# A change to a kernel

A Trainium2 kernel in raw Bass. Each change is traced through the code before it is run; then its result is given, and at the end why.

## The inputs

From the reference program:

~~~python
D_MODEL = 2048
BATCH = 1
SEQ = 512
DEPTH = 2
ROPE_THETA = 10000.0
ROPE_DIM = 64
Q_BLOCK = 128
NORM_EPS = 1e-6
NEG_INF = -1e30
DA_HEADS = 4
DA_QK_DIM = 64
DA_V_DIM = 128
DA_WIDTH = DA_HEADS * DA_V_DIM
DA_SUBLN_EPS = 1e-5
SW_HEADS = 16
SW_KV_HEADS = 2
SW_HEAD_DIM = 64
SW_WINDOW = 128
SW_WIDTH = SW_HEADS * SW_HEAD_DIM
SW_KV_WIDTH = SW_KV_HEADS * SW_HEAD_DIM
MLA_HEADS = 4
MLA_NOPE_DIM = 128
MLA_ROPE_DIM = 64
MLA_V_DIM = 128
MLA_Q_RANK = 512
MLA_KV_RANK = 512
MLA_WIDTH = MLA_HEADS * MLA_V_DIM
D_MIX = DA_WIDTH + SW_WIDTH + MLA_WIDTH
IN_SPLITS = (
    2 * DA_HEADS * DA_QK_DIM, 2 * DA_HEADS * DA_QK_DIM, DA_WIDTH, DA_WIDTH,
    SW_WIDTH, SW_KV_WIDTH, SW_KV_WIDTH, SW_WIDTH,
    MLA_Q_RANK, MLA_KV_RANK, MLA_ROPE_DIM, MLA_WIDTH,
)
D_IN = 5952
DEPTH_2 = 1
D_MIX_2 = D_MODEL
POOL_WIDTH = D_MIX_2 // 2
SSM_WIDTH = D_MIX_2 - POOL_WIDTH
POOL_WINDOWS = (2, 4, 8, 16)
N_POOL_GROUPS = len(POOL_WINDOWS)
POOL_GROUP = POOL_WIDTH // N_POOL_GROUPS
def setup_inputs(seed=0):
    out = dict(first_inputs(seed))
    for name, value in second_inputs(seed + 1).items():
        if name != "x":
            out[name + "_2"] = value
    return out
def setup_inputs(seed=0):
    import zlib
    import numpy as np
    out = dict(_drawn_inputs(seed))
    spreads = {}
    factors = {'diff_subln_w': 2.817,
     'sink_logits': 4.522,
     'mla_q_norm_w': 8.0,
     'mla_kv_norm_w': 8.0,
     'norm_gain_2': 8.0,
     'pool_scale_2': 23.295,
     'a_re_2': 64.0,
     'a_im_2': 62.968,
     'log_dt_2': 64.0,
     'b_re_2': 64.0,
     'b_im_2': 64.0,
     'c_re_2': 64.0,
     'c_im_2': 64.0,
     'final_gain_2': 7.711,
     'p_2': 8.0,
     'w_ple_2': 8.0,
     'w_ple_gate_2': 8.0}
    for name, (base, spread) in spreads.items():
        noise = np.random.default_rng([zlib.crc32(name.encode()), seed]).standard_normal(out[name].shape)
        drawn = base * np.exp(spread * noise) if base else spread * noise
        out[name] = __import__('jax').numpy.asarray(drawn.astype(out[name].dtype))
    for name, factor in factors.items():
        out[name] = (out[name] * factor).astype(out[name].dtype)
    return out
~~~

## The kernel

This version passes the check below. Parts that the changes do not touch are left out, as marked.

~~~python
from contextlib import ExitStack
import numpy as np
import concourse.bass as bass
from concourse import mybir
F32 = mybir.dt.float32
F32R = mybir.dt.float32r
BF16 = mybir.dt.bfloat16
I32 = mybir.dt.int32
ALU = mybir.AluOpType
ACT = mybir.ActivationFunctionType
AX = mybir.AxisListType.X
P = 128
T = 512
TT = T // P
D = 2048
KT = D // P
LAYERS = 2
# ... lines 18 to 33 left out
PARAM_LAYOUT = [("pre", 32), ("post", 32), ("sub", 2), ("qn", 8), ("kvn", 8), ("gain2", 16), ("pscale", 8),
# ... lines 35 to 118 left out
        self.eng, self.sem, self.n, self.i, self.per = eng, sem, 0, None, 0
    def link(self, ins):
        ins.then_inc(self.sem, 1)
        self.n += 1
        self.eng.wait_ge(self.sem, self.n if self.i is None else self.i * self.per + self.n)
# ... lines 124 to 134 left out
def build_program(nc, x, positions, w_in, w_uq, w_ukv, w_out, p_2, w_in_2, w_pool_2, w_glu_2, w_out_2, w_ple_2,
                  w_ple_gate_2, params, ssm_params, consts, out):
    at, UNITS, ROUNDS = plan_units()
    with ExitStack() as ctx:
        def sb(name, shape, dt=F32):
            return ctx.enter_context(nc.sbuf_tensor(name, shape, dt))
        def sem(name):
            return ctx.enter_context(nc.semaphore(name))
# ... lines 143 to 146 left out
        tiles = sb("tiles", [P, KT, T])
# ... lines 148 to 156 left out
        sin_t = sb("sin_t", [P, T])
        rstd = sb("rstd", [P, T])
        cst = sb("cst", [P, CONST["end"]])
        ones = sb("ones", [P, P])
# ... lines 161 to 165 left out
        ident, perm = cst[:, 0:128], cst[:, 452:580]
# ... lines 167 to 173 left out
        gate = att[:, 6144:7168].rearrange("p (f n) -> p f n", f=2)
        tanh_g = att[:, 7168:8192].rearrange("p (f n) -> p f n", f=2)
        sq = att[:, 8192:9216].rearrange("p (f n) -> p f n", f=2)
        rstd_lat = sq[:, 1]
# ... lines 178 to 185 stand in the diff
        def C(name, i=0, n=None):
            o, w = c_at[name]
            return col[:, o + i:o + i + (n or 1)]
        b_st = att[:, 0:2048].rearrange("p (k r n) -> p k r n", k=8, r=2)
        c_st = att[:, 2048:4096].rearrange("p (k r n) -> p k r n", k=8, r=2)
        cs_sn = [(att[:, 4096:4608], att[:, 4608:5120]), (cos_t[:], sin_t[:])]
# ... lines 192 to 201 left out
        tanh_s = [cos_t, sin_t]
# ... lines 203 to 222 left out
        gemm_ps = ctx.enter_context(nc.psum_tensor("gemm_ps", [P, 2, T], F32))
        s_ps = ctx.enter_context(nc.psum_tensor("s_ps", [P, 2, T], F32))
        to_ps = ctx.enter_context(nc.psum_tensor("to_ps", [P, 4, T], F32))
        t_ps, o_ps = to_ps[:, 0:2], to_ps[:, 2:4]
        a_scores = [s_ps[:, :, :], to_ps[:, 1:3]]
        x_dram = nc.dram_tensor("x_scratch", [P, KT, T], F32).ap()
        gate_dram = nc.dram_tensor("gate_scratch", [P, KT, T], F32).ap()
        ple_dram = nc.dram_tensor("ple_scratch", [P, LAYERS, 2, 2, T], F32).ap()
# ... lines 231 to 238 left out
        ready = sem("ready")
        dve_own, act_own = sem("dve_own"), sem("act_own")
        hi_done, act_ready = sem("hi_done"), sem("act_ready")
# ... lines 242 to 247 stand in the diff
        rot_in = [sem(f"rot_in{b}") for b in range(4)]
        gate_tanh, gate_done, gate_out = sem("gate_tanh"), sem("gate_done"), sem("gate_out")
        gates_in, x_back, x_out = sem("gates_in"), sem("x_back"), [sem(f"x_out{c}") for c in range(3)]
# ... lines 251 to 276 left out
        fin_gained, pool_scaled = sem("fin_gained"), sem("pool_scaled")
        fin_in, fin_scaled, fin_out = sem("fin_in"), sem("fin_scaled"), sem("fin_out")
        NORMS = {}
# ... lines 280 to 283 left out
        NORMS = {k: i for i, k in enumerate(order)}
# ... lines 285 to 288 left out
        SSQ = {"x0": 1, "cq0": 2, "ckv0": 3, "post0": 4, "x1": 5, "cq1": 6, "ckv1": 7, "post1": 8, "x2": 9, "fin": 10}
# ... lines 290 to 293 left out
        SCALE = {"A": 64 ** -0.5, "B": 64 ** -0.5, "C": 192 ** -0.5}
# ... lines 295 to 313 left out
        POOL_LAST = (2, 3, 0, 1)
        for l in range(LAYERS):
            for key, t0 in (("bg1", 8), ("bg0", 4), ("cg", 12), ("ag", 0)):
                for r in range(2):
# ... lines 318 to 323 stand in the diff
            def slot_free(u):
                sp.wait_ge(wlo_done, u + 1)
            def load(u, slot, dst, src, inc=32):
                sp.dma_start(dst, src).then_inc(raw_in[slot], inc)
# ... lines 328 to 333 left out
            def wide_cols(key, w, col0, pairs, after=0):
                u0 = at[key][0] + 4 * after
                with sp.Fori(0, pairs) as i:
# ... lines 337 to 339 left out
            def rotate(l, br, views, first=0):
                for k, (t, sems) in enumerate(views, first):
                    n = l * ROPE_N + ROPES[br] + k
                    for s, v in sems:
                        sp.wait_ge(s, v)
                    if n >= 4:
                        sp.wait_ge(roped, n - 3)
                    for p in range(0, P, 32):
                        sp.dma_start(rot[n % 4][p:p + 32], t[p ^ 32:(p ^ 32) + 32]).then_inc(rot_in[n % 4], 16)
            for l in range(LAYERS):
# ... lines 350 to 372 left out
                if l:
                    sp.wait_ge(ssq_out, SSQ[f"x{l}"])
                rotate(l, "C", [(tiles[:, 9], [(bank_taken[0], at[("uq", l)][1] + 4)]),
                                (tiles[:, 10], [(bank_taken[1], at[("uq", l)][1] + 4)]),
                                (tiles[:, 8], [(bank_taken[1], at[("ckr", l)][1] + 2)])])
# ... lines 378 to 391 left out
                for n in range(8):
                    slot_free(u0 + n)
                    load(None, n % 4, wide_slot(w_raw, n % 4), w[:, 2 * n:2 * n + 2, A_V:A_V + 512])
                    if n in (4, 7):
                        sp.wait_ge(p_tp, l * ATT_ITEMS + 16)
# ... lines 397 to 462 left out
            sp.wait_ge(ahead_out, 32 * LAYERS)
            for f in range(2):
                sp.wait_ge(bank_taken[f], at[("wo2", 0)][1] + 9)
            for l in range(LAYERS):
                for c in range(2):
                    for f in range(2):
# ... lines 469 to 483 stand in the diff
        @block.gpsimd
        def _(pool):
            pool.nop().then_inc(wlo_done, RING)
            with pool.Fori(0, UNITS // RING) as i:
                for s in range(RING):
                    for half in range(2):
                        k = slice(2 * half, 2 * half + 2)
# ... lines 491 to 499 stand in the diff
            split_to = [0]
            def split_one(u, slot, turn):
                act.wait_ge(raw_in[slot], turn * 32 + 32)
                act.wait_ge(mm_done, u * 2 + 2)
                for k in range(0, UK, 2):
                    act.copy(w_hi[:, slot, k:k + 2], w_raw[:, slot, k:k + 2]).then_inc(whi_done, 1)
# ... lines 506 to 522 left out
            def warm(norm):
                act.wait_ge(eps_set, 1)
                act.activation(C("warm", NORMS[norm]), C("eps"), ACT.Sqrt)
            def root(norm, warmed=False):
                i, to = NORMS[norm], rstd_lat if norm[0] == "c" else rstd[:]
                if not warmed:
                    warm(norm)
# ... lines 530 to 535 stand in the diff
                act.wait_ge(bank_taken[f], gate_rounds[n] + 2)
                if n:
                    act.wait_ge(gate_done, 2 * n)
                act.activation(tanh_g[:, f], gate[:, f], ACT.Tanh, scale=0.5).then_inc(gate_tanh, 1)
# ... lines 540 to 542 left out
            def exp_step(l, br, m):
# ... lines 544 to 549 left out
                if br == "B":
                    w0 = 0 if qb else 128
                    for j in range(4):
                        v = prob[n % 3][:, j * 256 + w0:(j + 1) * 256]
                        act.activation(v, v, ACT.Exp, bias=sm[:, 4 + j:5 + j], scale=SCALE[br],
                                       accum_out=sm[:, 8 + j:9 + j])
                    act.activation(sm[:, 12:16], sm[:, 16:20], ACT.Exp).then_inc(exped, 1)
                else:
                    nk = (qb + 1) * 128
                    for c in range(2 if br == "A" else 1):
                        src = s_ps[:, n % 2, 0:nk] if br == "C" else a_scores[n % 2][:, c, 0:nk]
                        last = act.activation(prob[n % 3][:, c * 512:c * 512 + nk], src, ACT.Exp,
                                              bias=sm[:, 4 + c:5 + c], scale=SCALE[br],
                                              accum_out=sm[:, 8 + c:9 + c])
                    last.then_inc(exped, 1)
            def pt_step(l, br, m):
# ... lines 566 to 570 left out
                if br == "B":
                    v = t_ps[:, :, :].rearrange("p a (s k q) -> p (a s) k q", s=2, k=2)
                    o = prob_t[:, b, :].rearrange("p (a k q) -> p a k q", a=4, k=2)
                    if qb:
                        act.copy(prob_t[:, b, :], t_ps[:, :, :].rearrange("p a n -> p (a n)")).then_inc(p_copied, 1)
                    else:
                        act.copy(o[:, :, 1], v[:, :, 1]).then_inc(p_copied, 1)
                else:
                    nk = (qb + 1) * 128
                    act.copy(prob_t[:, b, 0:nk], t_ps[:, 0, 0:nk]).then_inc(p_copied, 1)
            def split_y(l, i):
# ... lines 582 to 587 left out
                act.activation(act_hi[:, i], tiles[:, kt], ACT.Copy, scale=0.5).then_inc(hi_done, 1)
            def qk_split(l, i):
# ... lines 590 to 592 left out
                act.copy(qk_high(ROPE_A[i]), tiles[:, ROPE_A[i]]).then_inc(qk_hi, 1)
# ... lines 594 to 659 left out
            for l in range(LAYERS):
                through(("ckv", l), 4)
                root(f"cq{l}")
                for kt in range(4):
# ... lines 664 to 666 left out
                    act.copy(sub_hi[:, kt], tiles[:, 4 + kt]).then_inc(lat_hi, 1)
                through(("uq", l), 4)
                if l == 0:
# ... lines 670 to 673 left out
                    act.activation(C("elam", 0, 4), o_ps[:, 1, 0:4], ACT.Exp).then_inc(lam_exp, 1)
                through(("bg1", l), 2)
                root(f"ckv{l}")
                for kt in range(4):
                    act.wait_ge(lat_in, 8 * l + 4 + kt + 1)
                    act.wait_ge(mm_done, unit_end(("uq", l), 4))
                    act.copy(sub_hi[:, kt], tiles[:, kt]).then_inc(lat_hi, 1)
# ... lines 681 to 701 left out
                act.activation(att[:, 2048:4096], att[:, 2048:4096], ACT.Sqrt).then_inc(sub_sqrt, 1)
# ... lines 703 to 716 left out
                if l == LAYERS - 1:
                    act.wait_ge(roped, LAYERS * ROPE_N)
                    act.dma_start(sin_t[:, 0:POLE_COLS], ssm_params[:, 0:POLE_COLS]).then_inc(poles_in, 16)
# ... lines 720 to 725 left out
                    act.activation(half_sin, ang, ACT.Sin, scale=0.5)
# ... lines 727 to 729 left out
                for i in range(4):
                    act.copy(sub_hi[:, i], gates_b[:, 4 + i]).then_inc(ahead_hi, 1)
                through(("wo", l), 31)
                warm(f"post{l}")
                for f in range(2):
                    act.wait_ge(mm_done, unit_end(("wo", l), 31) + f + 1)
# ... lines 736 to 742 stand in the diff
                        act.copy(gates_b[:, 2 + 4 * f:4 + 4 * f, 256 * c:256 * c + 256],
                                 (s_ps, t_ps)[c][:, f, :].rearrange("p (k n) -> p k n", k=2)).then_inc(ahead_taken, 1)
                ahead_take(0)
                through(("wo", l), 32)
                for kt in range(KT):
# ... lines 748 to 753 left out
                    act.wait_ge(xnew, KT * l + kt + 1)
                    act.wait_ge(mm_done, unit_end(("wo", l), 32))
                    act.activation(act_hi[:, kt], tiles[:, kt], ACT.Copy,
                                   scale=C("pre", 16 + kt) if l == 0 else C("gain2", kt)).then_inc(hi_done, 1)
# ... lines 758 to 763 left out
                if l == LAYERS - 1:
# ... lines 765 to 773 left out
            def turns(n):
# ... lines 775 to 779 left out
                for h in range(2):
                    mark = own.mark(act.activation(s[:, h * CHUNKS:(h + 1) * CHUNKS], chunk_no, ACT.Identity,
                                                   bias=C("magic", 0), scale=scol[:, 1, 2 * n + h:2 * n + h + 1]))
                own.wait(mark)
                act.activation(s, s, ACT.Identity, bias=C("magic", 1)).then_inc(turns_done, 1)
            def trig(n):
# ... lines 786 to 789 left out
                act.activation(c, c, ACT.Sin, bias=C("half_pi"), scale=-TWO_PI_SAFE).then_inc(trig_done, 1)
            def gelu_square(k):
                act.wait_ge(gelu_y, k + 1)
                own.link(act.activation(o_ps[:, k % 2], tiles[:, 8 + k], ACT.Square))
                act.activation(o_ps[:, k % 2], o_ps[:, k % 2], ACT.Identity, bias=C("gelu_1"),
                               scale=0.044715).then_inc(gelu_sq, 1)
            def gelu(k):
                act.wait_ge(gelu_in, k + 1)
                act.activation(o_ps[:, k % 2], o_ps[:, k % 2], ACT.Tanh, scale=0.7978845608028654).then_inc(gelu_tanh, 1)
            def gates_out(r):
                act.wait_ge(ssm_tp, 4)
                if r:
                    act.wait_ge(gate_out, 16 * (SPILLED * LAYERS + r))
                for f in range(2):
                    act.wait_ge(mm_done, unit_end(("sg", 0), 4 * r + 3) + f + 1)
                    act.copy(gate_raw[:, f], gemm_ps[:, f, :]).then_inc(bank_taken[f], 1)
                for f in range(2):
                    act.wait_ge(bank_taken[f], at[("sg", 0)][1] + r + 2)
                act.wait_ge(gates_in, 16 * LAYERS)
# ... lines 809 to 847 left out
            def pool_split_hi(r):
                for k in range(2):
# ... lines 850 to 852 left out
                    act.copy(sub_hi[:, 2 * (r % 2) + k], tiles[:, 2 * GROUPS[r] + k]).then_inc(pool_hi, 1)
# ... lines 854 to 856 left out
            act.wait_ge(ahead_out, 32 * LAYERS)
# ... lines 858 to 870 left out
            for k in range(8):
                act.activation(act_hi[:, k], tiles[:, 8 + k], ACT.Copy, scale=0.5).then_inc(hi_done, 1)
# ... lines 873 to 880 left out
            def split_y2(kt):
                if kt == 0:
                    act.wait_ge(y_ready, LAYERS * Y_GATED + 1)
                if kt == 8:
                    act.wait_ge(y_ready, LAYERS * Y_GATED + 2)
                    act.wait_ge(mm_done, unit_end(("glu", 0), 20))
                act.activation(act_hi[:, (kt + 8) % 16], tiles[:, kt], ACT.Copy,
                               scale=0.5 if kt < 8 else 0.25).then_inc(hi_done, 1)
            for r in range(8):
                last = glu_unit(r, 1)
                through(("glu", 0), last)
                act.wait_ge(mm_done, unit_end(("glu", 0), last) + 1)
# ... lines 893 to 896 left out
                act.activation(tanh2, gemm_ps[:, 0, :], ACT.Tanh, scale=0.5).then_inc(bank_taken[0], 1)
# ... lines 898 to 904 left out
            for kt in range(8, KT):
# ... lines 906 to 910 left out
            for k in range(2):
                act.copy(sub_hi[:, k], p_feat[:, k]).then_inc(pt_hi, 1)
            through(("wo2", 0), 34)
            act.wait_ge(mm_done, unit_end(("wo2", 0), 34))
            for kt in range(KT):
                act.wait_ge(bank_taken[kt % 2], at[("wo2", 0)][1] + kt // 2 + 2)
                act.copy(act_hi[:, kt], tiles[:, kt]).then_inc(hi_done, 1)
# ... lines 918 to 921 left out
            with act.Fori(0, 7) as i:
                u0, r0 = at[("pleg", 0)]
                for s in range(RING - 1):
                    split_one(i * RING + (u0 + RING + s), s, i + (u0 + RING) // RING)
                for f in range(2):
                    if f:
                        split_one(i * RING + (u0 + 2 * RING - 1), RING - 1, i + (u0 + RING) // RING)
# ... lines 929 to 947 stand in the diff
            tt, ts, stt = dve.tensor_tensor, dve.tensor_scalar, dve.scalar_tensor_tensor
            def round_done(key, last_unit, f):
                dve.wait_ge(mm_done, last_unit * 2 + (2 * RING + 2 * at[key][0] + f + 1))
            def take(f, dst, scale=rstd, ps=gemm_ps):
                if scale is None:
                    dve.tensor_copy(dst, gemm_ps[:, f, :]).then_inc(bank_taken[f], 1)
                else:
                    tt(dst, ps[:, f, :], scale[:], ALU.mult).then_inc(bank_taken[f], 1)
            def lo_part(version, kt, scale, place=None):
                slot = kt if place is None else place
                dve.wait_ge(hi_done, VERS[version] + slot + 1)
                if scale is None:
                    ins = tt(act_lo[:, slot], tiles[:, kt], act_hi[:, slot].bitcast(F32), ALU.subtract)
                else:
                    ins = stt(act_lo[:, slot], tiles[:, kt], scale, act_hi[:, slot].bitcast(F32), ALU.mult, ALU.subtract)
                ins.then_inc(act_ready, 1)
            def square_sum(first):
                for kt in range(4):
# ... lines 966 to 968 left out
                    else:
# ... lines 970 to 973 left out
                        else:
                            ins.then_inc(ssq_in, 1)
            def rms(norm, dst=None):
                to = rstd_lat if norm[0] == "c" else rstd[:]
# ... lines 978 to 983 stand in the diff
                own.wait(mark)
            def latent(l, which, first, gain):
                n0 = 8 * l + 4 * which
                for kt in range(5):
                    if kt < 4:
                        stt(tiles[:, first + kt], tiles[:, first + kt], C(gain, 4 * l + kt), rstd_lat,
# ... lines 990 to 1004 left out
            def gate_end(n):
                for f in range(2):
                    dve.wait_ge(gate_tanh, 2 * n + f + 1)
                    stt(gate[:, f], tanh_g[:, f], 1.0, gate[:, f], ALU.add, ALU.mult).then_inc(gate_done, 1)
# ... lines 1009 to 1032 left out
            def max_step(l, br, m):
# ... lines 1034 to 1039 left out
                if br == "B":
                    w0 = 0 if qb else 128
                    dve.wait_ge(p_tp, n - 2)
                    for j in range(4):
                        last = dve.tensor_tensor_reduce(prob[n % 3][:, 256 * j + w0:256 * j + 256],
                                                        s_ps[:, j // 2, j % 2 * 256 + w0:j % 2 * 256 + 256],
                                                        band[:, w0:256], 1.0, -3e38, ALU.add, ALU.max, sm[:, j:j + 1])
                    last.then_inc(shifted, 1)
                    dve.wait_ge(shifted, l * 16 + m + 1)
                    sink, neg_sink = (C(k, 16 * l + 4 * h, 4).rearrange("p (s a) -> p a s", s=2)
# ... lines 1050 to 1200 left out
            for l in range(LAYERS):
# ... lines 1202 to 1220 left out
                        dve.tensor_copy(C("rcol", 0, 4), t_ps[:, 0, :].rearrange("p (t n) -> p t n", t=4)[:, :, 0])\
# ... lines 1222 to 1238 left out
                rope(l, "C", [tiles[:, 9]])
# ... lines 1240 to 1246 left out
                        rope(l, "C", [tiles[:, 10], tiles[:, 8]], 1)
# ... lines 1248 to 1261 left out
                        ins = ts(tiles[:, 8 + 2 * b + t], (s_ps, o_ps)[b][:, t, :], C("rcol", 2 * b + t), None, ALU.mult)
# ... lines 1263 to 1290 left out
                for f, dst in enumerate((k_b, v_feat)):
                    round_done(("bkv", l), 3, f)
                    tt(dst, o_ps[:, f, :], rstd[:], ALU.mult).then_inc(kv_taken, 1)
# ... lines 1294 to 1302 left out
                dve.tensor_copy(v_b, o_ps[:, 0, :].rearrange("p (t n) -> p t n", t=4)).then_inc(v_in, 1)
# ... lines 1304 to 1316 left out
                for first, count in ((0, 2), (2, 2), (4, 3)):
                    with dve.Fori(0, count) as i:
# ... lines 1319 to 1326 left out
                    own.leave(count)
# ... lines 1328 to 1332 left out
                    if l == LAYERS - 1 and first == 0:
                        pole_angles()
                    elif l == LAYERS - 1 and first == 2:
                        pole_inputs()
                dve.nop().then_inc(ssq_in, 1)
# ... lines 1338 to 1344 stand in the diff
                    if kt < KT:
                        if kt >= 14:
                            dve.wait_ge(bank_taken[kt % 2], at[("wo", l)][1] + 9)
                        if kt:
                            dve.wait_ge(xnew, KT * l + kt)
                        own.link(tt(o_ps[:, 1, :], tiles[:, kt], o_ps[:, 0, :], ALU.mult))
                        stt(tiles[:, kt], o_ps[:, 1, :], C("post", 16 * l + kt), wide[:, kt],
                            ALU.mult, ALU.add).then_inc(xnew, 1)
                    if 1 <= kt <= KT:
                        dve.wait_ge(xnew, KT * l + kt)
                        lo_part(f"x{l + 1}", kt - 1, pre[kt - 1])
                    if 10 <= kt < 16:
                        dve.wait_ge(sq_done, KT * (l + 1) + kt - 1)
# ... lines 1358 to 1364 left out
                dve.wait_ge(sq_done, KT * (l + 2))
                own.link(tt(wide[:, 14], wide[:, 14], wide[:, 15], ALU.add))
                dve.nop().then_inc(ssq_in, 1)
            rms(f"x{LAYERS}")
# ... lines 1369 to 1372 left out
            for s in x_out[:2]:
                dve.wait_ge(s, 16 * LAYERS)
# ... lines 1375 to 1399 left out
            dve.wait_ge(x_out[2], 16 * LAYERS)
# ... lines 1401 to 1603 left out
            for r in range(8):
# ... lines 1605 to 1607 left out
                stt(tiles[:, 8 + r], tanh2, 1.0, gemm_ps[:, 1, :], ALU.add, ALU.mult).then_inc(bank_taken[1], 1)
# ... lines 1609 to 1622 left out
                if r == 2:
                    dve.wait_ge(wp_taken, 8)
                    dve.nop().then_inc(y_ready, 1)
# ... lines 1626 to 1630 left out
            dve.wait_ge(x_back, 16 * (LAYERS + 1))
# ... lines 1632 to 1636 left out
            def ple_take(r):
# ... lines 1638 to 1640 left out
                dve.tensor_copy(wide[:, 2 * r:2 * r + 2], (s_ps, o_ps)[r % 2][:, :, :]).then_inc(ple_taken, 1)
# ... lines 1642 to 1654 left out
            dve.wait_ge(ahead_back, 16 * 4 * LAYERS)
            own.link(dve.memset(cos_t[:], 0.0))
            for f in range(2):
                dve.nop().then_inc(pleg_tanh, 1)
            with dve.Fori(0, 7) as i:
                own.enter(i, 6)
                for f in range(2):
# ... lines 1662 to 1664 left out
                    stt(w, sq[:, f], 1.0, w, ALU.add, ALU.mult).then_inc(pleg_tanh, 1)
                    dve.wait_ge(pleg_tanh, i * 2 + (f + 3))
                    own.link(stt(t, w, 0.5, t, ALU.mult, ALU.add))
                    own.link(tt(sin_t[:], t, t, ALU.mult))
                    own.link(tt(cos_t[:], cos_t[:], sin_t[:], ALU.add))
            own.leave(7)
            dve.nop().then_inc(ssq_in, 1)
            for f in range(2):
                w, t = wide[:, 14 + f], tiles[:, 14 + f]
                dve.wait_ge(bank_taken[f], 7 + (at[("pleg", 0)][1] + 2))
# ... lines 1675 to 1686 stand in the diff
            sub_op = (sub_hi, sub_lo)
            def product(ps, left_hi, left_lo, right_hi, right_lo, first, last):
                pe.matmul(ps, left_hi, right_hi, start=first, stop=False, skip_group_check=True)
                pe.matmul(ps, left_hi, right_lo, start=False, stop=False, skip_group_check=True)
                return pe.matmul(ps, left_lo, right_hi, start=False, stop=last, skip_group_check=True)
            def unit(u, slot, rnd, banks, op, k0, nk, first, last, ps=gemm_ps, ready=None):
                pe.wait_ge(wlo_done, u + (RING + 1))
                for f, jobs in enumerate(banks):
# ... lines 1695 to 1698 left out
                    for n, job in enumerate(jobs):
                        for k in range(nk):
                            st, en = first and k == 0, last and k == nk - 1
# ... lines 1702 to 1704 left out
                            if job[0] == "f":
                                mm = product(ps[:, f, :], job[1](w_hi[:, slot, k]), job[1](w_lo[:, slot, k]),
                                             a_hi, a_lo, st, en)
                            else:
                                _, t, c, w, o = job
                                mm = product(gemm_ps[:, f, o:o + w], a_hi[:, t * 128:(t + 1) * 128],
                                             a_lo[:, t * 128:(t + 1) * 128], w_hi[:, slot, k, c:c + w],
                                             w_lo[:, slot, k, c:c + w], st and n == 0, en)
                    if len(banks) == 1:
                        mm.then_inc(mm_done, 2)
                    elif jobs:
                        mm.then_inc(mm_done, 1)
# ... lines 1717 to 1719 left out
            def tokens_unit(u, slot, op, k0, first, last):
                pe.wait_ge(wlo_done, u + (RING + 1))
                hi, lo = wide_slot(w_hi, slot), wide_slot(w_lo, slot)
                for t in range(TT):
                    for k in range(2):
                        a_hi, a_lo = (v[:, k0 + k, t * 128:(t + 1) * 128] for v in op)
                        mm = product((s_ps, o_ps)[t // 2][:, t % 2, :], a_hi, a_lo, hi[:, k], lo[:, k],
                                     first and k == 0, last and k == 1)
                    if t % 2:
                        mm.then_inc(mm_done, 1)
# ... lines 1730 to 1741 left out
            def ones_product(norm, squares=(sq[:, 0],), lasts=None):
                pe.wait_ge(ssq_in, SSQ[norm])
                for i, s in enumerate(squares):
                    if i and lasts is not None:
# ... lines 1746 to 1759 stand in the diff
                for k in range(2):
                    mm = product((s_ps, t_ps)[c][:, f, :], sub_hi[:, 2 + k, cut], sub_lo[:, 2 + k, cut], sub_hi[:, k],
                                 sub_lo[:, k], k == 0, k == 1)
                mm.then_inc(ahead_mm, 1)
            def first_pairs(key, version, layers_done):
                u0, r0 = at[key]
                for j in range(4):
# ... lines 1767 to 1771 left out
                    for k in range(UK):
                        first, last, kt = j == 0 and k == 0, j == 3 and k == 3, 4 * j + k
                        pe.wait_ge(hi_done, VERS[version] + kt + 1)
                        for p, f, w in groups:
                            ps, slot = (gemm_ps, s_ps)[p][:, f, :], (2 * j + p) % RING
                            if first and p and layers_done:
                                pe.wait_ge(ahead_taken, 4 * layers_done - 2)
                            pe.matmul(ps, w_hi[:, slot, k, w], act_hi[:, kt], start=first, stop=False, skip_group_check=True)
                            pe.matmul(ps, w_lo[:, slot, k, w], act_hi[:, kt], start=False, stop=False, skip_group_check=True)
                        ready_tiles(version, kt + 1)
                        for p, f, w in groups:
                            ps, slot = (gemm_ps, s_ps)[p][:, f, :], (2 * j + p) % RING
                            mm = pe.matmul(ps, w_hi[:, slot, k, w], act_lo[:, kt], start=False, stop=last,
                                           skip_group_check=True)
                            if k == UK - 1:
                                mm.then_inc(mm_done, 1)
            def rope(l, br, views, first=0):
                for k, (t, sems) in enumerate(views, first):
# ... lines 1790 to 1794 left out
            def score_step(l, br, m):
# ... lines 1796 to 1811 left out
                if br == "B":
# ... lines 1813 to 1816 left out
                    for a in range(2):
                        for s in range(2):
                            mm = pe.matmul(s_ps[:, a, s * 256 + w0:(s + 1) * 256],
# ... lines 1820 to 1822 left out
                    mm.then_inc(scores, 1)
# ... lines 1824 to 1839 left out
                for c in range(2) if br == "A" else (n % 2,):
                    mm = pe.matmul((a_scores[n % 2] if br == "A" else s_ps)[:, c, q], ident_b[:], mask_b[:],
                                   start=False, stop=True, skip_group_check=True)
                mm.then_inc(scores, 1)
            def tp_step(l, br, m):
# ... lines 1845 to 1853 left out
                for a, k in blocks:
                    mm = pe.transpose(t_ps[:, a, k * 128:(k + 1) * 128],
                                      prob[n % 3][:, a * 512 + k * 128:a * 512 + (k + 1) * 128], ident)
                mm.then_inc(p_tp, 1)
            def pv_step(l, br, m):
# ... lines 1859 to 1868 left out
                if br == "B":
                    g = h // 2
                    for s in range(2):
                        for a in range(2):
                            for k in range(0 if qb else 1, 2):
                                mm = pe.matmul(o_ps[64 * a:64 * a + 64, s, q],
# ... lines 1875 to 1877 left out
                else:
                    v0 = 8 if br == "A" else 4
                    for k in range(qb + 1):
                        mm = pe.matmul(o_ps[:, 1 if br == "A" else h % 2, q], tiles[:, v0 + k, h * 128:(h + 1) * 128],
# ... lines 1882 to 1900 left out
            for l in range(LAYERS):
# ... lines 1902 to 1908 left out
                for j in range(4):
                    pe.wait_ge(wlo_done, u0 + j + (RING + 1))
                    for k in range(UK):
                        mm = product(t_ps[:, 1, :], w_hi[:, j, k, 0:128], w_lo[:, j, k, 0:128], act_hi[:, 4 * j + k],
# ... lines 1913 to 1923 left out
                for t in range(TT):
                    mm = pe.transpose(t_ps[:, 0, t * 128:(t + 1) * 128], rstd[:, t * 128:(t + 1) * 128], ident)
# ... lines 1926 to 1939 left out
                for k in range(4):
                    mm = product(gemm_ps[:, 1, :], w_hi[:, 3, k, 0:128], w_lo[:, 3, k, 0:128], sub_hi[:, k],
                                 sub_lo[:, k], k == 0, k == 3)
                mm.then_inc(mm_done, 2)
# ... lines 1944 to 1970 left out
                for j in range(4):
                    one_pair(("bq0", l), 0, j)
                    if j == 2:
                        pe.wait_ge(sub_sq, l + 1)
                        pe.wait_ge(p_copied, l * ATT_ITEMS + 32)
                        for k in range(4):
                            mm = pe.matmul((s_ps if k < 2 else t_ps)[:, k % 2, :], ones[:],
                                           att[:, 512 * k:512 * k + 512], start=True, stop=True)
                        mm.then_inc(sub_mm, 1)
                pe.wait_ge(o_taken, 12 * l + 8)
                for j in range(4):
                    unit(at[("bkv", l)][0] + j, j, None, PAIR, wide_op, j * UK, UK, j == 0, j == 3, o_ps)
# ... lines 1983 to 1986 left out
                for j in range(4):
                    one_pair(("bq", l), 1, j)
                    if j == 1:
                        pe.wait_ge(kv_taken, 2 * l + 2)
                        for t in range(TT):
                            mm = pe.transpose(o_ps[:, 0, t * 128:(t + 1) * 128], v_feat[:, t * 128:(t + 1) * 128], ident)
                        mm.then_inc(v_tp, 1)
# ... lines 1994 to 1999 left out
                for j in range(2, 4):
                    one_pair(("wo", l), 0, j, tiles_of=f"y{l}")
                pairs(("wo", l), 7, first=1)
                for j in range(4):
# ... lines 2004 to 2011 stand in the diff
            first_pairs(("si", 0), f"x{LAYERS}", LAYERS)
            pe.wait_ge(ahead_taken, 4 * LAYERS)
            one_pair(("si", 0), 2, 0, ps=t_ps)
            ones_product(f"x{LAYERS}", [wide[:, 0], wide[:, 14]])
            for j in range(1, 4):
                one_pair(("si", 0), 2, j, ps=t_ps)
            def state_rows(v):
                for k in range(8):
                    for r in range(2):
                        ps = (s_ps if k < 4 else t_ps)[:, k % 4 // 2, (k % 2) * 256 + r * 128:(k % 2) * 256 + r * 128 + 128]
                        mm = pe.transpose(ps, c_raw[:, r, k].rearrange("p d n -> p (d n)") if v == 1 else bd[:, r, k], ident)
                mm.then_inc(ssm_tpc, 1)
# ... lines 2024 to 2036 left out
            for n in range(32):
                k, q = n // 4, n % 4
                for r in range(2):
                    mm = pe.matmul(o_ps[32 * q:32 * q + 32, 0, 32 * k:32 * k + 32], bd[:, r, k, 32 * q:32 * q + 32],
                                   c_st[:, k, r, 32 * q:32 * q + 32], start=r == 0, stop=r == 1)
            mm.then_inc(ssm_tpc, 1)
# ... lines 2043 to 2047 left out
            def inputs_step(m):
# ... lines 2049 to 2057 left out
                for r in range(2):
# ... lines 2059 to 2061 left out
                    for h, ch in enumerate(chs):
                        mm = pe.matmul(ps[h], ab_st[ch, k, r], x_k[ch, 0], start=False, stop=True)
                        if r == 1:
                            mm.then_inc(bu_done, 1)
# ... lines 2066 to 2087 left out
            done = 4
            for m in range(STEPS):
                for u in range(done, units_by(m)):
                    one_pair(("sg" if u < 16 else "pg" if u < 32 else "pi", 0), u % 16 // 4, u % 4)
                done = units_by(m)
# ... lines 2093 to 2137 left out
            def ple_product(r):
# ... lines 2139 to 2141 left out
                unit(u, u % RING, None, PAIR, sub_op, 0, 2, True, True, (s_ps, o_ps)[r % 2])
# ... lines 2143 to 2153 left out
            for j in range(4):
                one_pair(("pleg", 0), 0, j, tiles_of="h")
            pairs(("pleg", 0), 7, first=1)
            for j in range(4):
# ... lines 2158 to 2164 stand in the diff
    import numpy as _np
    import concourse.bacc as _bacc
    from concourse import mybir as _mybir
    from concourse.bass_utils import run_bass_kernel_spmd as _run
# ... lines 2169 to 2183 left out
    args.append(nc.dram_tensor("out_dram", (P, KT, T), _mybir.dt.float32, kind="ExternalOutput").ap())
    build_program(nc, *args)
    r = _run(nc, [arrays], core_ids=[0])
    return _np.ascontiguousarray(r.results[0]["out_dram"].transpose(2, 1, 0)).reshape(1, T, D)
~~~

## The check

Each version is built for the chip and then run in the instruction-level simulator with its race detector on. The run must end, and the outputs must be finite and agree with the reference within bounds. A version can fail by a data race, a semaphore race, a deadlock, NaN or inf, wrong values, a read of memory that it has not written, or a refusal by the build. The simulator fills memory that was never written with NaN and refuses most reads of bytes that still belong to an earlier tile.

## Change 1, to the kernel above

~~~diff
--- before.py
+++ after.py
@@ -178,8 +178,10 @@
         rot = [att[:, T * b:T * b + T] for b in range(4)]
         wide = att[:, 0:8192].rearrange("p (k n) -> p k n", k=KT)
         last_sqs = [rstd[:], sq[:, 1]]
+        inv_diag = rstd[:].rearrange("p (t n) -> p t n", t=TT)
         c_at, n = {}, 0
-        for name, w in PARAM_LAYOUT + [("prod", 4), ("lam", 2), ("elam", 4), ("rcol", 4), ("half_pi", 1), ("magic", 2), ("eps", 1), ("warm", 10), ("gelu_1", 1), ("neg_sink", 32)]:
+        for name, w in PARAM_LAYOUT + [("prod", 4), ("lam", 2), ("elam", 4), ("rcol", 4), ("half_pi", 1), ("magic", 2), ("eps", 1), ("warm", 10), ("gelu_1", 1), ("neg_sink", 32), ("root4", 4),
+                                       ("inv4", 4)]:
             c_at[name] = (n, w)
             n += w
         assert n <= 240
@@ -242,6 +244,7 @@
         sq_done = sem("sq_done")
         ssq_in, ssq_out, sqrt_done, rstd_done = (sem(k) for k in ("ssq_in", "ssq_out", "sqrt_done", "rstd_done"))
         eps_set, last_sq = sem("eps_set"), sem("last_sq")
+        inv_ready, spread_done = sem("inv_ready"), sem("spread_done")
         rcol_tp, rcol_done = sem("rcol_tp"), sem("rcol_done")
         lat_in, lat_hi, lat_ready = sem("lat_in"), sem("lat_hi"), sem("lat_ready")
         rope_mm, roped = sem("rope_mm"), sem("roped")
@@ -318,6 +321,7 @@
                     gate_rounds.append(at[(key, l)][1] + r)
                     gate_tile.append(t0 + 2 * r)
         N_PAR = 2
+        POOL_FROM = 11
         block = ctx.enter_context(nc.Block())
         @block.sync
         def _(sp):
@@ -469,15 +473,14 @@
                         sp.dma_start(wide[:, 8 + 4 * l + 2 * c + f].rearrange("p (k n) -> p k n", k=2),
                                      ple_dram[:, l, f, :, 256 * c:256 * c + 256]).then_inc(ahead_back, 16)
             wide_cols(("pleg", 0), wpg, UC, 7, after=1)
-            for c in range(6):
-                sp.wait_ge(fin_scaled, 2 * c + 2)
-                sp.dma_start(out[:, 2 * c:2 * c + 2, :], tiles[:, 2 * c:2 * c + 2, :]).then_inc(fin_out, 16)
-                if c % 2:
-                    k = 12 + c // 2 if c < 5 else 14
-                    sp.wait_ge(pool_scaled, c // 2 + 1 if c < 5 else 4)
-                    n = 1 if c < 5 else 2
-                    sp.dma_start(out[:, k:k + n, :], tiles[:, k:k + n, :]).then_inc(fin_out, 16)
-            sp.wait_ge(fin_out, 144)
+            def store(done, count, k, n):
+                sp.wait_ge(done, count)
+                sp.dma_start(out[:, k:k + n, :], tiles[:, k:k + n, :]).then_inc(fin_out, 16)
+            for c in range(5):
+                store(fin_scaled, 2 * c + 2, 2 * c, 2)
+                store(pool_scaled, c + 1, POOL_FROM + c, 1)
+            store(fin_scaled, POOL_FROM, 10, 1)
+            sp.wait_ge(fin_out, 16 * 11)
             for s in x_out:
                 sp.wait_ge(s, 16 * LAYERS)
             sp.wait_ge(gate_out, 16 * (SPILLED * LAYERS + 8))
@@ -491,9 +494,9 @@
                         pool.wait_ge(whi_done, i * (2 * RING) + (2 * s + half + 1))
                         ins = pool.tensor_tensor(w_lo[:, s, k], w_raw[:, s, k], w_hi[:, s, k].bitcast(F32), ALU.subtract)
                     ins.then_inc(wlo_done, 1)
-            pool.wait_ge(fin_gained, 5)
-            for kt in range(12, KT):
-                pool.tensor_tensor(tiles[:, kt], tiles[:, kt], rstd[:], ALU.mult).then_inc(pool_scaled, 1)
+            for kt in range(POOL_FROM, KT):
+                pool.wait_ge(fin_gained, max(4, kt - POOL_FROM + 2))
+                pool.tensor_tensor(tiles[:, kt], tiles[:, kt], sin_t[:], ALU.mult).then_inc(pool_scaled, 1)
         @block.scalar
         def _(act):
             own = Chain(act, act_own)
@@ -530,6 +533,10 @@
                 act.wait_ge(ssq_out, i + 1)
                 act.activation(to, o_ps[:, 0, :], ACT.Sqrt, bias=C("eps"),
                                scale=1.0 / (512 if norm[0] == "c" else D)).then_inc(sqrt_done, 1)
+            def token_root(norm):
+                act.wait_ge(ssq_out, NORMS[norm] + 1)
+                act.activation(C("root4", 0, 4), o_ps[:, 1, 0:4], ACT.Sqrt, bias=C("eps"),
+                               scale=1.0 / D).then_inc(sqrt_done, 1)
             def split_act(version, kt, src, scale):
                 act.activation(act_hi[:, kt], src, ACT.Copy, scale=scale).then_inc(hi_done, 1)
             def gate_step(n, f):
@@ -736,7 +743,7 @@
                     if f:
                         act.wait_ge(ssq_in, SSQ[f"post{l}"])
                     act.activation(last_sqs[f], gemm_ps[:, f, :], ACT.Square).then_inc(last_sq, 1)
-                root(f"post{l}", warmed=True)
+                token_root(f"post{l}")
                 def ahead_take(c):
                     act.wait_ge(ahead_mm, 4 * l + 2 * c + 2)
                     for f in range(2):
@@ -929,19 +936,26 @@
                     act.wait_ge(mm_done, i * 8 + (unit_end(("pleg", 0), 3) + f + 1))
                     act.wait_ge(pleg_tanh, i * 2 + (f + 1))
                     act.activation(sq[:, f], gemm_ps[:, f, :], ACT.Tanh, scale=0.5).then_inc(bank_taken[f], 1)
+            def gained(kt):
+                act.activation(tiles[:, kt], tiles[:, kt], ACT.Copy, scale=C("fgain", kt)).then_inc(fin_gained, 1)
             for f in range(2):
                 act.wait_ge(mm_done, unit_end(("pleg", 0), 31) + f + 1)
                 act.wait_ge(pleg_tanh, 14 + f + 1)
                 act.activation(sq[:, f], gemm_ps[:, f, :], ACT.Tanh, scale=0.5).then_inc(bank_taken[f], 1)
                 if f:
                     warm("fin")
+                else:
+                    act.wait_ge(ssq_in, SSQ["fin"])
+                    for kt in (POOL_FROM, POOL_FROM + 1):
+                        gained(kt)
                 act.wait_ge(fin_in, f + 1)
-                act.wait_ge(ssq_in, SSQ["fin"])
                 act.activation((rstd, sin_t)[f][:], tiles[:, 14 + f], ACT.Square).then_inc(last_sq, 1)
-            root("fin", warmed=True)
-            for kt in range(12, KT):
-                own.link(act.activation(tiles[:, kt], tiles[:, kt], ACT.Copy, scale=C("fgain", kt)))
-                act.nop().then_inc(fin_gained, 1)
+            token_root("fin")
+            gained(POOL_FROM + 2)
+            act.wait_ge(spread_done, LAYERS + 2)
+            act.copy(sin_t[:], s_ps[:, 0, :]).then_inc(fin_gained, 1)
+            for kt in range(POOL_FROM + 3, KT):
+                gained(kt)
         @block.vector
         def _(dve):
             own = Chain(dve, dve_own)
@@ -978,6 +992,13 @@
                 dve.wait_ge(sqrt_done, NORMS[norm] + 1)
                 dve.reciprocal(to if dst is None else dst, to).then_inc(rstd_done, 1)
                 dve.wait_ge(rstd_done, NORMS[norm] + 1)
+            def token_rms(norm, done):
+                dve.wait_ge(sqrt_done, NORMS[norm] + 1)
+                own.link(dve.reciprocal(C("inv4", 0, 4), C("root4", 0, 4)))
+                tt(inv_diag, ident.unsqueeze(1).broadcast_to([P, TT, P]),
+                   C("inv4", 0, 4).unsqueeze(2).broadcast_to([P, TT, P]), ALU.mult).then_inc(inv_ready, 1)
+                dve.wait_ge(spread_done, done)
+                dve.nop().then_inc(rstd_done, 1)
             def scale_raw(first, count):
                 for k in range(first, first + count):
                     mark = own.mark(tt(tiles[:, k], tiles[:, k], rstd[:], ALU.mult))
@@ -1338,7 +1359,7 @@
                 for f in range(2):
                     dve.wait_ge(last_sq, 2 * l + f + 1)
                     dve.tensor_copy(tiles[:, 14 + f], gemm_ps[:, f, :]).then_inc(bank_taken[f], 1)
-                rms(f"post{l}", o_ps[:, 0, :])
+                token_rms(f"post{l}", l + 1)
                 dve.wait_ge(x_back, 16 * (l + 1))
                 pre = [C("pre", 16 + kt) if l == 0 else C("gain2", kt) for kt in range(KT)]
                 for kt in range(KT + 2):
@@ -1675,12 +1696,9 @@
                 stt(w, sq[:, f], 1.0, w, ALU.add, ALU.mult).then_inc(pleg_tanh, 1)
                 dve.wait_ge(pleg_tanh, 14 + f + 3)
                 stt(t, w, 0.5, t, ALU.mult, ALU.add).then_inc(fin_in, 1)
-            dve.wait_ge(sqrt_done, NORMS["fin"] + 1)
-            dve.reciprocal(o_ps[:, 1, :], rstd[:]).then_inc(rstd_done, 1)
-            dve.wait_ge(rstd_done, NORMS["fin"] + 1)
-            dve.tensor_copy(rstd[:], o_ps[:, 1, :]).then_inc(fin_gained, 1)
-            for kt in range(12):
-                stt(tiles[:, kt], tiles[:, kt], C("fgain", kt), o_ps[:, 1, :], ALU.mult, ALU.mult).then_inc(fin_scaled, 1)
+            token_rms("fin", LAYERS + 1)
+            for kt in range(POOL_FROM):
+                stt(tiles[:, kt], tiles[:, kt], C("fgain", kt), o_ps[:, 0, :], ALU.mult, ALU.mult).then_inc(fin_scaled, 1)
         @block.tensor
         def _(pe):
             wide_op = (act_hi, act_lo)
@@ -1746,14 +1764,22 @@
                         pe.wait_ge(last_sq, lasts + i)
                     mm = pe.matmul(o_ps[:, 0, :], ones[:], s, start=i == 0, stop=i == len(squares) - 1)
                 mm.then_inc(ssq_out, 1)
+            def token_sums(square, first, last):
+                for t in range(TT):
+                    mm = pe.matmul(o_ps[:, 1, t:t + 1], square[:, t * P:(t + 1) * P], ones[:, 0:1], start=first and t == 0,
+                                   stop=last, skip_group_check=True)
+                return mm
             def first_square(norm, square):
                 pe.wait_ge(ssq_in, SSQ[norm])
-                pe.matmul(o_ps[:, 0, :], ones[:], square, start=True, stop=False, skip_group_check=True)
-            def last_squares(squares, lasts):
-                for i, s in enumerate(squares):
-                    pe.wait_ge(last_sq, lasts + i + 1)
-                    mm = pe.matmul(o_ps[:, 0, :], ones[:], s, start=False, stop=i == 1, skip_group_check=True)
-                mm.then_inc(ssq_out, 1)
+                token_sums(square, True, False)
+            def last_square(square, count, last):
+                pe.wait_ge(last_sq, count)
+                mm = token_sums(square, False, last)
+                if last:
+                    mm.then_inc(ssq_out, 1)
+            def spread(count, ps=o_ps):
+                pe.wait_ge(inv_ready, count)
+                pe.matmul(ps[:, 0, :], ones[:], rstd[:], start=True, stop=True).then_inc(spread_done, 1)
             def ple_ahead(l, c, f):
                 cut = slice(256 * c + 128 * f, 256 * c + 128 * f + 128)
                 pe.wait_ge(ahead_ready, 4 * l + 4)
@@ -2004,8 +2030,10 @@
                     one_pair(("wo", l), 7, j)
                     if j == 2:
                         first_square(f"post{l}", sq[:, 0])
+                last_square(last_sqs[0], 2 * l + 1, False)
+                last_square(last_sqs[1], 2 * l + 2, True)
                 ple_ahead(l, 0, 0)
-                last_squares(last_sqs, 2 * l)
+                spread(l + 1)
                 ple_ahead(l, 0, 1)
                 ple_ahead(l, 1, 0)
                 ple_ahead(l, 1, 1)
@@ -2158,7 +2186,10 @@
                 one_pair(("pleg", 0), 7, j)
                 if j == 2:
                     first_square("fin", cos_t[:])
-            last_squares([rstd[:], sin_t[:]], 2 * LAYERS)
+            last_square(rstd[:], 2 * LAYERS + 1, False)
+            last_square(sin_t[:], 2 * LAYERS + 2, True)
+            spread(LAYERS + 1)
+            spread(LAYERS + 1, s_ps)
 _INS = ["x", "positions", "w_in", "w_uq", "w_ukv", "w_out", "p_2", "w_in_2", "w_pool_2", "w_glu_2", "w_out_2",
         "w_ple_2", "w_ple_gate_2"]
 def kernel(**inputs):
~~~

### Trace

1. Hunks in order.
- `inv_diag` views `rstd` as [P,4,128]; `root4`, `inv4` add 8 columns to `col`.
- New semaphores `inv_ready`, `spread_done`; `POOL_FROM = 11`.
- SP: 11 stores instead of 9, on `fin_scaled`, `pool_scaled`, `fin_out`.
- Pool: tiles 11..15 times `sin_t`, a `fin_gained` wait per tile.
- ACT: `token_root` reads `o_ps[:, 1, 0:4]` and replaces `root` for post and fin.
- ACT end: `gained` increments `fin_gained` directly; `s_ps[:, 0]` is copied to `sin_t`.
- DVE: `token_rms` writes `inv4` and `rstd`; it replaces `rms(post)` and the final reciprocal and copy; the final `stt` reads `o_ps[:, 0]` for kt 0..10.
- PE: `token_sums` accumulates into `o_ps[:, 1, 0:4]`; `spread` writes `o_ps[:, 0]` or `s_ps[:, 0]`; called after "wo" and "pleg".

2. Space. The known entries of `col` are 106 printed parameters, `fgain` (16) and 63 old extras, 185, now 193. The rest of `PARAM_LAYOUT` is left out, so the total against `assert n <= 240` cannot be formed. The total semaphore count is also not printed.

3. Arithmetic. `matmul(o_ps[:, 1, t:t+1], square[:, t*P:(t+1)*P], ones[:, 0:1])` gives out[m] = sum over partitions of square[k, 128t+m], the sum for token 128t+m. `inv_diag[p, t, n] = ident[p, n] * inv4[p, t]`. The ones product gives out[m, 128t+n] = inv4[n, t] on every partition, which is what the old reciprocal left in `o_ps[:, 0]`. Operands are fp32 in SBUF, start at partition 0, and outputs lie within one bank.

4. Do four columns in one bank overwrite each other? `o_ps[:, 1]` is `to_ps[:, 3]`, one 2 KiB bank. Only t=0 of the first square has `start`. The Trainium skill, "PSUM — Partial Sum Buffer", states that this clears the bits of the whole bank on the written quadrants, and that later groups on disjoint columns then overwrite. Columns 1..3 overwrite once, then both last squares accumulate. The printed matmuls in between target `gemm_ps`, so no start hits this bank.

5. Is the bank free at `first_square`? It waits `ssq_in >= SSQ[norm]`, raised by `dve.nop()` late in the DVE stream. Earlier DVE uses of `o_ps[:, 1]` (`kv_taken`, attention takes, `ple_take`) precede it by whole phases. Most of their waits are left out. The old final code wrote this bank from DVE after the same point.

6. Post norm, l=0 and l=1. PE waits `last_sq` 1, 2 (l=1: 3, 4), the values the old `lasts + i + 1` gave. One `ssq_out` increment per norm remains; `token_root` waits `NORMS+1`. DVE waits `sqrt_done`, links the reciprocal, then writes `rstd`. The last PE read of `rstd` as a square precedes the matmul carrying `ssq_out`; the Trainium skill, "TensorE: Matmul & The Clock Gate", states that matmuls end in program order. `spread(l+1)` waits `inv_ready` 1, 2; DVE waits `spread_done` 1, 2 before reading `o_ps[:, 0]`. Its write to `o_ps[:, 1]` follows ACT's read through `sqrt_done`.

7. Later writers. `rstd` is next written by `root("x1")` after `ssq_out`, whose matmul follows `spread` on PE. `o_ps[:, 0]` is next written by `ones_product`, after `ssq_in` from the DVE `nop` behind the kt loop. `root4` of the next norm is written after `ssq_out`, itself behind a later `ssq_in`, so after the linked reciprocal. `rstd_done` still rises once per norm, by a `nop` behind the `spread_done` wait, so later `rms` counts hold.

8. A cycle from the reordered PE tail? Order: last squares, `ple_ahead(l,0,0)` (waits `ahead_ready >= 4l+4`), `spread`. If DVE raised `ahead_ready` only after `token_rms`, PE and DVE would block. In the old code `ple_ahead(l,0,0)` stood before `last_squares`, on which DVE's `rms` depended, so `ahead_ready` is raised before that point. ACT: `token_root`, then `ahead_take(0)` waits `ahead_mm >= 4l+2`, which needs `spread`, which needs `inv_ready`, which needs only `sqrt_done`, already issued. No cycle.

9. Final ACT, f=0. After the Tanh it now waits `ssq_in >= 10`, raised after DVE's loop of 7 trips. That loop needs ACT's loop only, which is finished. `gained(11)`, `gained(12)` scale in place. DVE wrote those tiles in trips 5 and 6 and read them for `sin_t = t*t`, all linked, the chain ending in a linked add before `dve.nop().then_inc(ssq_in)`. The squares in `cos_t` are therefore taken unscaled. The Square into `rstd` and `sin_t` stays behind this wait by ACT program order, so the dropped second wait loses nothing.

10. `fin_gained` counts on ACT: g11=1, g12=2, g13=3, copy=4, g14=5, g15=6. All increments come from ACT, whose queue the PSUM page calls strict FIFO. Pool waits: kt 11: max(4,2)=4; 12: 4; 13: 4; 14: 5; 15: 6. Each tile has its gain and `sin_t` behind its wait, and 6 is reached.

11. `sin_t` and `s_ps[:, 0]`. `spread_done` reaches 3 with the `o_ps` spread and 4 with the `s_ps` one. DVE waits `LAYERS+1 = 3`, ACT `LAYERS+2 = 4`. The copy overwrites `sin_t` after PE read it as a square, since that matmul precedes both spreads; ACT's own Square wrote it before `last_sq` 6. `s_ps` was last read by `ple_take`, far upstream of `inv_ready` 3 on DVE. ACT reads the `s_ps` bank while DVE reads `to_ps[:, 2]`, and PE's second spread writes `s_ps` while DVE reads `to_ps[:, 2]`: different banks.

12. Tiles 14, 15 on ACT. `gained(14)` overwrites what the Square read, with no link. The Square raised `last_sq`, PE waited on it, and ACT waited `ssq_out` in `token_root` before `gained(14)`. DVE's writes are covered by `fin_in` 1, 2. `gained(11)` then `gained(12)` touch separate tiles.

13. DVE end. kt 0..10 are DVE's own tiles, written in linked instructions of the loop; 11..15 belong to ACT then Pool. DVE writes `rstd` after ACT's Square and PE's read, through `last_sq` 5, `ssq_out`, `sqrt_done`. Pool no longer reads `rstd`, so the removed copy leaves no reader without data. Each `stt` has one PSUM input.

14. Stores. c=0: `fin_scaled` 2, tiles 0-1; `pool_scaled` 1, tile 11. c=2: 6, tiles 4-5; 3, tile 13. c=4: 10, tiles 8-9; 5, tile 15. Then `fin_scaled` 11, tile 10. All 16 tiles are stored once; 11 DMAs give 176 = 16*11, and only the full count is awaited.

15. No fault follows from the printed lines. The riskiest new access is ACT's copy into `sin_t` with Pool's read of it, closed by `act.wait_ge(spread_done, LAYERS + 2)` and `max(4, kt - POOL_FROM + 2)`. Open points are the column total, the semaphore total and earlier users of `o_ps[:, 1]`, each at least partly in lines left out. The version is expected to pass.

Verdict before the run: it passes the check (chance of passing: 80 in 100).

### Result

The version passed the check. It also gave the right result on a Trainium2 chip.

## Why change 1 passed

A near version failed with a data race:

~~~text
PsumBankConflict: PSUM bank conflict (core 0): DVE READ(to_ps) and the earlier Activation READ(to_ps) both use PSUM bank 6, partitions 0-31, and nothing orders them: the earlier instruction is Activation instruction #1727 and engine DVE is only synchronized with Activation instructions through #1725.
Prior Instruction I-5051 : ACT TensorCopy wait:S[spread_done]>=3 out=[dt.float32@sin_t_set:[[512, 128], [1, 512]]] in=[dt.float32@to_ps_set+1024:[[2048, 128], [1, 512]]]  update:S[fin_gained]++1
[cut]
~~~

From that version to this one:

~~~diff
--- before.py
+++ after.py
@@ -953,6 +953,6 @@
             token_root("fin")
             gained(POOL_FROM + 2)
-            act.wait_ge(spread_done, LAYERS + 1)
-            act.copy(sin_t[:], o_ps[:, 0, :]).then_inc(fin_gained, 1)
+            act.wait_ge(spread_done, LAYERS + 2)
+            act.copy(sin_t[:], s_ps[:, 0, :]).then_inc(fin_gained, 1)
             for kt in range(POOL_FROM + 3, KT):
                 gained(kt)
@@ -1778,7 +1778,7 @@
                 if last:
                     mm.then_inc(ssq_out, 1)
-            def spread(count):
+            def spread(count, ps=o_ps):
                 pe.wait_ge(inv_ready, count)
-                pe.matmul(o_ps[:, 0, :], ones[:], rstd[:], start=True, stop=True).then_inc(spread_done, 1)
+                pe.matmul(ps[:, 0, :], ones[:], rstd[:], start=True, stop=True).then_inc(spread_done, 1)
             def ple_ahead(l, c, f):
                 cut = slice(256 * c + 128 * f, 256 * c + 128 * f + 128)
@@ -2190,4 +2190,5 @@
             last_square(sin_t[:], 2 * LAYERS + 2, True)
             spread(LAYERS + 1)
+            spread(LAYERS + 1, s_ps)
 _INS = ["x", "positions", "w_in", "w_uq", "w_ukv", "w_out", "p_2", "w_in_2", "w_pool_2", "w_glu_2", "w_out_2",
         "w_ple_2", "w_ple_gate_2"]
~~~

The easiest place to break is the final norm, where two engines need the spread reciprocals at the same time: DVE's `stt(..., o_ps[:, 0, :], ...)` and ACT's copy into `sin_t` for Pool, which cannot read PSUM. The deciding rule is in the Trainium skill, "PSUM — Partial Sum Buffer": two engines may not be on one bank and quadrant at once, reads against reads included, and colliding reads return wrong data. The message applies the same rule.

In the near version `act.copy(sin_t[:], o_ps[:, 0, :])` and DVE both waited for `spread_done >= 3` and then read `to_ps[:, 2]`. The message's offset `to_ps_set+1024` is 2 × 512 elements, and after two banks of `gemm_ps` and two of `s_ps` that is bank 6. The DVE instruction is cut from the message; it is likely the first final `stt`. DVE had last synchronised with ACT at #1725, likely `token_root`'s `sqrt_done`, and the copy is #1727.

The DVE read also stands in the passing kernel. There `spread(LAYERS + 1, s_ps)` writes a second copy into another bank, and ACT reads only that one, after `act.wait_ge(spread_done, LAYERS + 2)`, count 4. ACT's read of `o_ps[:, 1, 0:4]` is ordered before DVE by `sqrt_done`. The chip run was right once; other timings are not run.

The trace in hindsight. Step 11 decided it: `spread_done` 3 for DVE, 4 for ACT, and ACT on `s_ps` while DVE reads `to_ps[:, 2]`. The near version fails exactly where that separation is missing. One count in step 2 is false: the printed old extras sum to 61, not 63, so the known entries of `col` are 183 before the change and 191 after it. The total stays open in either case, so the verdict does not change.

The pass settles the three open doubts for the build and the simulator: the column total, the semaphore total and earlier users of `o_ps[:, 1]`. Steps 2 and 5 rested on left-out lines. Step 8 inferred where `ahead_ready` is raised from the old order, and step 11's "last read by `ple_take`" rested on unprinted code. Step 7 leaned on a `dve.nop()` increment without noting that a nop is no completion signal; that `nop` follows a wait or a link.

To carry over. When a change gives one PSUM result a second reader on another engine, check the bank and quadrant, not only the producer's semaphore: two reads of one bank and quadrant released by the same count collide unless one is ordered after the other or reads a copy in a different bank.
